# A change to a kernel

A Trainium2 kernel in raw Bass. Each change is traced through the code before it is run; then its result is given, and at the end why.

## The inputs

From the reference program:

~~~python
D_MODEL = 2048
BATCH = 1
SEQ = 256
DEPTH = 1
N_BRANCH = 4
BRANCH_W = 1024
POOL_W = BRANCH_W
POOL_WINDOWS = (2, 4, 8, 16)
POOL_GROUPS = len(POOL_WINDOWS)
POOL_GW = POOL_W // POOL_GROUPS
SGU_W = BRANCH_W
SGU_HEADS = 8
SGU_HD = SGU_W // SGU_HEADS
CHUNK = 128
N_Q_HEADS = 16
N_KV_HEADS = 2
Q_PER_KV = N_Q_HEADS // N_KV_HEADS
HEAD_DIM = 64
ATTN_W = N_Q_HEADS * HEAD_DIM
KV_W = N_KV_HEADS * HEAD_DIM
WINDOW = 128
BLOCK = 128
NUM_BUCKETS = 32
MAX_DISTANCE = 128
CONV_W = BRANCH_W
CONV_K = 31
ALPHA = (2 * DEPTH) ** 0.25
BETA = (8 * DEPTH) ** -0.25
LN_EPS = 1e-5
IN_SPLITS = (POOL_W, POOL_W,
             SGU_W, SGU_W, SGU_W,
             ATTN_W, KV_W, KV_W, ATTN_W,
             2 * CONV_W, CONV_W,
             N_BRANCH * D_MODEL)
D_IN = sum(IN_SPLITS)
SPLIT_POINTS = [int(p) for p in np.cumsum(IN_SPLITS)[:-1]]
GRID_W = 64
CTX_LEN = 256
HEAD_DIM_2 = 128
N_GROUPS = 4
HEADS_PER_GROUP = D_MODEL // (N_GROUPS * HEAD_DIM_2)
Q_BLOCK = 128
def setup_inputs(seed=0):
    out = dict(first_inputs(seed))
    for name, value in second_inputs(seed + 1).items():
        if name != "x":
            out[name + "_2"] = value
    return out
def setup_inputs(seed=0):
    import zlib
    import numpy as np
    out = dict(_drawn_inputs(seed))
    spreads = {}
    factors = {'pool_scale': 6.865,
     'sgu_ln_g': 8.0,
     'sgu_ln_b': 8.0,
     'sgu_b': 5.784,
     'attn_sinks': 8.0,
     'rel_bias': 6.721,
     'conv_b': 8.0,
     'conv_ln_g': 8.0,
     'conv_ln_b': 8.0,
     'g_attn_2': 8.0,
     'g_ffn_2': 4.424,
     'na_rpb_2': 8.0,
     'gqa_gq_2': 8.0,
     'gqa_gk_2': 8.0,
     'mla_gq_2': 8.0,
     'mla_gkv_2': 8.0,
     'diff_lq1_2': 3.697,
     'diff_lk1_2': 3.157,
     'diff_lq2_2': 5.384,
     'diff_lk2_2': 8.0,
     'diff_gsub_2': 8.0,
     'g_final_2': 2.735}
    for name, (base, spread) in spreads.items():
        noise = np.random.default_rng([zlib.crc32(name.encode()), seed]).standard_normal(out[name].shape)
        drawn = base * np.exp(spread * noise) if base else spread * noise
        out[name] = jnp.asarray(drawn.astype(out[name].dtype))
    for name, factor in factors.items():
        out[name] = (out[name] * factor).astype(out[name].dtype)
    return out
~~~

## The kernel

This version passes the check below. Parts that the changes do not touch are left out, as marked.

~~~python
import math
from contextlib import ExitStack
import numpy as np
import concourse.bass as bass
from concourse import mybir
F32 = mybir.dt.float32
F32R = mybir.dt.float32r
ALU = mybir.AluOpType
ACT = mybir.ActivationFunctionType
AX = mybir.AxisListType.X
BASE = 16512
KB = 1024
# ... lines 13 to 21 left out
XT, CT, ALL = (0, 1), (2, 3), (0, 1, 2, 3)
class Marks:
    def __init__(self):
        self.value, self.count, self.seen = {}, {}, set()
    def inc(self, sem, *key, by=1):
        n = self.count.get(id(sem), 0) + by
        self.count[id(sem)] = n
        assert key not in self.seen, key
        self.seen.add(key)
        assert self.value.get(key, (sem, n)) == (sem, n), key
        self.value[key] = (sem, n)
        return sem, by
# ... lines 34 to 43 left out
        self.eng, self.marks, self.dry, self.upto = eng, marks, dry, {}
    def wait_ge(self, *key):
        if self.dry:
            return
        sem, n = self.marks.value[key]
        if self.upto.get(id(sem), 0) < n:
            self.upto[id(sem)] = n
            self.eng.wait_ge(sem, n)
# ... lines 52 to 75 left out
        row, col = (t // 64).astype(np.float32), (t % 64).astype(np.float32)
# ... lines 77 to 84 left out
def flat(ap):
    return ap.rearrange("p a b -> p (a b)")
def f32(ap):
    return ap.bitcast(F32)
class Strip:
    def __init__(self, name, src, kts, ncols, stat, tbs, evac):
        self.name, self.src, self.kts, self.ncols = name, src, kts, ncols
        self.stat, self.tbs, self.evac = stat, tbs, evac
def program(nc, I, out):
    ctx = ExitStack()
    with ctx:
        sems = {}
        def S(name):
            if name not in sems:
                sems[name] = ctx.enter_context(nc.semaphore(name))
            return sems[name]
        def at(name, off, shape, dt=F32):
            assert off % 32 == 0
            return nc.alloc_sbuf_tensor_at(name, shape, dt, offset=BASE + off)
# ... lines 104 to 110 left out
        oFY = o; o += 16 * KB
        oMG = o; o += 16 * KB
        oR1 = o; o += 26 * KB
# ... lines 114 to 123 left out
        sg = at("sg", oSG, [128, 2, 512])
        acc = at("acc", oAC, [128, 2, 512])
        small_at = [oSM]
        def small(name, shape, dt=F32):
            n = 4
            for s in shape[1:]:
                n *= s
            t = at(name, small_at[0], shape, dt)
# ... lines 132 to 138 stand in the diff
        rope_off = small_at[0]
        ropeA = small("ropeA", [128, 2, 2, 128])
# ... lines 141 to 146 left out
        rs = small("rs", [128, 24])
# ... lines 148 to 153 left out
        acx = small("acx", [128, 2, 16])
# ... lines 155 to 158 left out
        scr_x1 = dram("scr_x1", [128, 2, 2048])
# ... lines 160 to 185 left out
        glT = at("glT", oR1 + 8 * KB, [128, 8, 286])
        d_o = at("d_o", oR1, [128, 8, 256])
# ... lines 188 to 200 left out
        x1 = at("x1", oR2, [128, 2, 2048])
        lnr = [at("lnr0", oS1, [128, 2048]), at("lnr1", oSW, [128, 2048])]
        hch = at("hch", oFY, [128, 16, 256], F32R)
# ... lines 204 to 211 stand in the diff
        rt = at("rt", oR1 + 24 * KB, [128, 512])
        pps = [at("pp", oR1 + 20 * KB, [128, 2, 512]), at("ppb", oS1, [128, 2, 512])]
# ... lines 214 to 220 left out
        gq_q = at("gq_q", M1, [128, 2, 4, 128])
# ... lines 222 to 238 left out
        x2 = at("x2", oMG, [128, 2, 2048])
        gta = at("gta", oSW, [128, 2, 512])
        x2p = at("x2p", M0, [128, 2, 2048])
        sqj = at("sqj", oFY + 2 * KB, [128, 2, 512])
        gst = at("gst", oEX, [16, 2, 128])
        fh, fl = at("fh", oFX, [128, 16, 256], F32R), at("fl", oFX + 16 * KB, [128, 16, 256], F32R)
# ... lines 245 to 251 stand in the diff
        gfx = at("gfx", oSG, [128, 2, 512])
        gfy = at("gfy", oFX, [128, 2, 2048])
        col, rows_of, r = {}, [], 0
        for name, src, n in (("c", I["c_2"].rearrange("a (r p) -> (a r) p", p=128), 16),
                             ("cc", I["c_ctx_2"].rearrange("(r p) -> r p", p=128), 16),
                             ("ga", I["g_attn_2"].rearrange("a (r p) -> (a r) p", p=128), 16),
                             ("gf", I["g_ffn_2"].rearrange("a (r p) -> (a r) p", p=128), 16),
                             ("cb", I["conv_b"].rearrange("a (r p) -> (a r) p", p=128), 8),
                             ("sb", I["sgu_b"][0], 8),
# ... lines 261 to 266 left out
        def pcol(name, k=0, n=1):
            return par[:, col[name] + k:col[name] + k + n]
        strips, by_name = [], {}
        def strip(name, src, kts, ncols, stat, tbs, evac, need=(), ktneed=None):
# ... lines 271 to 324 left out
        def win2(name, c0, n, tbs, evac, ktneed=None):
            strip(name, W2[:, c0:c0 + n], range(16), n, st2, tbs, evac, ktneed=ktneed)
        CTN = (("hcT", 1, 7), ("sq1", 1))
        win2("nkc", 512, 512, CT, ("copy", lambda tb: flat(na_k[:, tb, :, :]), CTN), lambda kt, tb: ("hcl", 1, kt // 2))
        win2("nvc", 1024, 512, CT, ("copy", lambda tb: na_v[:, tb, :], ()))
        win2("nq", 0, 512, XT, ("copy", lambda tb: flat(na_q[:, tb, :, :]), (("hxT", 7),)),
# ... lines 331 to 337 stand in the diff
        win2("dfk", 3904, 512, ALL, ("copy", lambda tb: flat(df_k[:, tb, :, :]), (("pv", "gq", 2), ("pv", "gq", 3))))
        win2("dfq", 3392, 512, XT, ("copy", lambda tb: flat(df_q[:, tb, :, :]), ()))
# ... lines 340 to 400 left out
        E = {s.name: s.end for s in strips}
        main_bank, k = {}, 0
        prior = {}
# ... lines 404 to 432 left out
        slots = [(0, 1) if len(rows) == 2 else (p % 2,) for p, (_, rows, _) in enumerate(pieces)]
# ... lines 434 to 445 left out
        B = {}
# ... lines 447 to 456 left out
        B["glT"] = [E["dg1"] + 2 + f // 2 for f in range(8)]
# ... lines 458 to 464 stand in the diff
        B["qk"] = [E["q1"] + 2 + f for f in range(5)]
        B["heads"] = [E["cg1"] + 6 + 10 * g for g in range(4)]
        B["yC"] = [E["bD3"] + 1 + f for f in range(4)]
# ... lines 468 to 474 stand in the diff
        B["gq"] = [E["gkv"] + 10, E["gkv"] + 12, E["gkv"] + 15, E["gkv"] + 17]
# ... lines 476 to 489 left out
        M = Marks()
        bank_of, sum_beat = {}, {}
        def side(*key):
            return banks[bank_of.get(key, 4)]
        def main_ps(s, tb):
            return banks[main_bank[s.name, tb]][:, 0:s.ncols]
        M = Marks()
        bank_of = {}
        def side(*key):
            return banks[bank_of.get(key, 4)]
# ... lines 500 to 527 left out
        def pool(eng, dry):
            W = Waits(eng, M, dry)
            beat = [0]
            def until(b):
                while beat[0] < b:
                    yield
            def power(t, n, *key):
                W.wait_ge("var", *key)
                eng.tensor_tensor(t, t, mhalf[:, 0:n], ALU.pow).then_inc(*M.inc(S("rstd"), "rstd", *key))
# ... lines 537 to 657 left out
            def na_bias():
                for h in range(4):
# ... lines 660 to 666 stand in the diff
                        W.wait_ge("biased", h - 2, 1)
                    for r in range(4):
                        src = bass.AP(tensor=scr_na.tensor, offset=(h * 15 + 7 - r) * 128 + 63,
                                      ap=[[60 * 128 - 1, 64], [128, 4], [1, 64]])
                        eng.dma_start(nab[n][(r % 2) * 64:(r % 2) * 64 + 64, r // 2, :, :], src) \
                            .then_inc(*M.inc(S(f"nab_in{n}"), "nab", h, r, by=16))
# ... lines 673 to 691 left out
                        power(sx[:, 10 + x:11 + x], 1, "df", h, x)
# ... lines 693 to 699 stand in the diff
                    yield from until(B["gT"][r] + 1)
                    W.wait_ge("gst", r)
                    eng.dma_start(scr_gate[r].rearrange("(c p) -> c p", p=128), gst[:, r, :]) \
                        .then_inc(*M.inc(S("gate_out"), "gate", r, by=16))
# ... lines 704 to 739 left out
        def act(eng, dry):
# ... lines 741 to 743 left out
            def until(b):
                while beat[0] < b:
                    yield
            def copy(dst, src):
                return eng.activation(dst, src, ACT.Copy)
# ... lines 749 to 859 left out
            def qk1():
                for k in range(5):
                    yield from until(B["qk"][k] + 1)
                    for i in range(2):
                        f = 2 * k + i
                        W.wait_ge("qkT", f)
                        dst = q_n[:, :, f, :] if f < 8 else kd[:, :, f - 8, :, :].rearrange("p t a b -> p t (a b)")
                        copy(dst, side("qkT", f)[:, 0:256].rearrange("p (t c) -> p t c", t=2)) \
                            .then_inc(*M.inc(S("qk1"), "qk", f))
            def heads1(g):
# ... lines 870 to 874 left out
                for bq in range(2):
                    for hh in range(4):
                        p = pb[:, hh, 0:128] if bq == 0 else pb[:, hh, 128:384]
                        n = 4 * bq + hh
                        eng.activation(p, p, ACT.Exp, bias=sx[:, 1, n:n + 1], scale=1.0,
                                       accum_out=sx[:, 2, n:n + 1]).then_inc(*M.inc(S("exp1"), "exp1", g, bq, hh))
# ... lines 881 to 887 stand in the diff
                            W.wait_ge("pv1", 0, g)
                        elif g >= 2:
                            W.wait_ge("pv1", 1, g - 2)
                        elif u == 0:
                            W.wait_ge("yT", "D", 3)
# ... lines 893 to 909 stand in the diff
                    W.wait_ge("ctn", tb)
                    if tb:
# ... lines 912 to 919 stand in the diff
                for tb in range(2):
                    yield from until(B["x1"] + 3 + 2 * tb)
                    W.wait_ge("x1", tb)
# ... lines 923 to 930 stand in the diff
                    n, r = len(src), src[0].shape[1]
                    W.wait_ge("T", key, i)
                    copy(dst, side("T", key, i)[0:r, 0:n * 128].rearrange("p (t c) -> p t c", t=n)) \
                        .then_inc(*M.inc(S("heads_T"), "Tc", key, i))
            def attend(c, h, b, scale, dst, bias=False):
# ... lines 936 to 939 left out
                for x in range(2):
                    src = pp[:, x, :] if bias else side("lg", c, h, x)[:, :]
# ... lines 942 to 986 left out
            def diff(h):
                b, u = B["df"][h], h % 2
                pp, pT, sx = pps[u], pTs[u], sm5[:, u, :]
                for x in range(2):
                    yield from until(b + 1 + 2 * x)
                    W.wait_ge("neg", "df", h, x)
                    for i in range(2):
                        eng.activation(pp[:, i, :], side("lg", "df", h, x, i)[:, :], ACT.Exp, bias=sx[:, 2 + i:3 + i],
                                       scale=0.125, accum_out=sx[:, 4 + i:5 + i]) \
# ... lines 996 to 1014 left out
            def ot_high():
                for h in range(8):
                    yield from until(B["ot"][h])
                    W.wait_ge("acc", "dfv", 3)
# ... lines 1019 to 1032 stand in the diff
                    W.wait_ge("rstd", "rms3", tb)
                    W.wait_ge("gx", 1, tb)
# ... lines 1035 to 1092 left out
        def dve(eng, dry):
# ... lines 1094 to 1097 left out
            def until(b):
                while beat[0] < b:
                    yield
# ... lines 1101 to 1108 left out
            def ada(p, x, l):
                two = len(pieces[p][1])
# ... lines 1111 to 1129 left out
            def ada_end(p):
                yield from until(sum_beat[p] + 1)
# ... lines 1132 to 1140 stand in the diff
                def ev(ins, step="ev"):
# ... lines 1142 to 1311 left out
            def sgu():
                for k in range(4):
                    tb, hp = k // 2, k % 2
# ... lines 1315 to 1322 left out
            def conv():
# ... lines 1324 to 1326 left out
                eng.memset(glT[:, :, 0:30], 0.0).then_inc(*M.inc(S("conv_zero"), "conv_zero"))
# ... lines 1328 to 1330 left out
                W.wait_ge("glT", 7)
                W.wait_ge("cw")
                for k in range(31):
                    for f in range(8):
# ... lines 1335 to 1350 stand in the diff
                    y = d_y[:, tb, s * 512:(s + 1) * 512]
# ... lines 1352 to 1355 left out
                    W.wait_ge("ev", f"ds{s}", tb)
                    tt(y, y, d_g[:, tb, s * 512:(s + 1) * 512], ALU.mult).then_inc(*M.inc(S("conv_out_dve"), "y_d", k))
            def heads1(g):
# ... lines 1359 to 1388 left out
                ts(sx[:, 1, :], sx[:, 0, :], -1.0, None, ALU.mult).then_inc(*M.inc(S("soft1"), "neg1", g))
# ... lines 1390 to 1392 left out
                W.wait_ge("exp1", g)
# ... lines 1394 to 1400 stand in the diff
                    ob = side("pv1", g)[:, 256 * bq:256 * bq + 256].rearrange("p (h d) -> p h d", h=4)
                    ri = sx[:, 4, 4 * bq:4 * bq + 4].unsqueeze(2).broadcast_to([128, 4, 64])
                    od = pb[:, bq, 0:256].rearrange("p (h d) -> p h d", h=4)
                    tt(od, ob, ri, ALU.mult).then_inc(*M.inc(S("soft1"), "od1", g, bq))
                for bq in range(2):
                    cg = c_g[:, bq, 256 * g:256 * g + 256]
                    W.wait_ge("od1", g, bq)
# ... lines 1408 to 1440 stand in the diff
                    W.wait_ge("mod", row, 3)
                W.wait_ge("exb_free", 4)
                for x in range(2):
                    stt(acx[:, x, :], mod[:, 1 + 2 * x, :], 1.0, pcol("ga", 0, 16), ALU.add, ALU.mult) \
                        .then_inc(*M.inc(S("acx"), "acx", x))
                for tb in range(2):
# ... lines 1447 to 1466 stand in the diff
                    W.wait_ge("stz", 3, tb)
                    eng.bn_aggr(mvz[:, tb, :], flat(stz[:, tb, :, :])).then_inc(*M.inc(S("ln_dve"), "mvz", tb))
# ... lines 1469 to 1472 left out
                for tb in range(2):
                    W.wait_ge("rstd", "ln1", tb)
                    for c in range(2):
# ... lines 1476 to 1478 left out
                        stt(x, x, mvz[:, tb, 0:1], lnr[0][:, cs], ALU.subtract, ALU.mult) \
                            .then_inc(*M.inc(S("x1"), "x1a", tb, c))
                        W.wait_ge("x1a", tb, c)
                        stt(x, x, rs[:, 2 + tb:3 + tb], lnr[1][:, cs], ALU.mult, ALU.add) \
                            .then_inc(*M.inc(S("x1"), "x1c", tb, c))
                    M.value["x1", tb] = M.value["x1c", tb, 1]
                yield from until(B["x1"] + 6)
# ... lines 1486 to 1498 stand in the diff
                s1 = cs[:, 1, 0:hd].unsqueeze(1).broadcast_to([128, g, hd])
# ... lines 1500 to 1681 left out
            def norm2():
                e = E["o3"]
                def power_in(tb):
                    W.wait_ge("sq2", 3, tb)
                    eng.tensor_reduce(rs[:, 16 + tb:17 + tb], smx[:, 0, 0, 4 * tb:4 * tb + 4], AX, ALU.add) \
# ... lines 1687 to 1706 stand in the diff
                    tt(fl[:, 4 * q:4 * q + 4, cs], sg[:, q % 2, :].rearrange("p (k c) -> p k c", k=4),
                       f32(fh[:, 4 * q:4 * q + 4, cs]), ALU.subtract).then_inc(*M.inc(S("hT_dve"), "h2l", tb, q))
# ... lines 1709 to 1711 left out
                for n in range(4):
# ... lines 1713 to 1726 stand in the diff
                            power_in(1)
            def hidden():
                for s in range(11):
                    for c in range(2):
# ... lines 1731 to 1733 left out
                        tt(flat(idl[:, kt:kt + 2, :]), side("idT", s, c)[:, :], f32(flat(idh[:, kt:kt + 2, :])),
                           ALU.subtract).then_inc(*M.inc(S("hidden_lo"), "idl", s, c))
            def final():
                for tb in XT:
# ... lines 1738 to 1743 left out
                    W.wait_ge("rstd", "rms3", tb)
                    W.wait_ge("gx", 2, tb)
                    r = rs[:, 22 + tb:23 + tb]
                    ts(gfy[:, tb, 1024:1536], gfy[:, tb, 1024:1536], r, None, ALU.mult) \
# ... lines 1748 to 1754 stand in the diff
                lo(kp)
# ... lines 1756 to 1788 left out
        def pe(eng, dry):
# ... lines 1790 to 1792 left out
            def until(b):
                while beat[0] < b:
                    yield
            def take(key, freed, last, hold=0):
                b = min(busy, key=lambda b: (busy[b], b))
                assert busy[b] <= beat[0], (key, beat[0], busy)
                busy[b] = max(last, hold)
                if b in owner:
                    W.wait_ge(*owner[b])
                owner[b] = freed
                bank_of[key] = b
                return banks[b]
            def mm(dst, l, r, start=True, stop=True):
                return eng.matmul(dst, l, r, start=start, stop=stop)
            def tr(dst, src):
                n = src.shape[0]
                return eng.transpose(dst, src, ident[0:n, 0:n])
# ... lines 1810 to 1915 left out
            def sgu():
                for j in range(4):
                    tb, hp = j // 2, j % 2
# ... lines 1919 to 1926 left out
            def conv():
                for f in range(8):
                    yield from until(B["glT"][f])
                    ps = take(("glT", f), ("glc", f), B["glT"][f] + 1)
                    W.wait_ge("ev", "dg1", 1)
                    for tb in range(2):
                        ins = tr(ps[:, tb * 128:(tb + 1) * 128], d_n[:, tb, f * 128:(f + 1) * 128])
                    ins.then_inc(*M.inc(S("side"), "glT", f))
                for j in range(4):
# ... lines 1936 to 1942 stand in the diff
            def qk1():
# ... lines 1944 to 1952 left out
            def heads1(g):
                u, b = g % 2, B["heads"][g]
                pb, pt = pbs[u], pts[u]
                for hp in range(2):
                    yield from until(b + hp)
                    for i in range(2):
# ... lines 1959 to 1964 left out
                        mm(ps[:, 128:384], q_n[off:off + 64, 1, fb, :],
# ... lines 1966 to 1982 stand in the diff
                        vk = slice(kv * 64, kv * 64 + 64)
                        o1, o2 = bo[:, hh * 64:hh * 64 + 64], bo[:, 256 + hh * 64:256 + hh * 64 + 64]
                        W.wait_ge("pt1", g, hp, i)
                        mm(o1, pt[:, i, 0:128], vv[:, 0, vk])
# ... lines 1987 to 1993 stand in the diff
                    ps = take((key + "T", *kp_key, kp), (freed, *kp_key, kp), b[kp] + 1)
                    for e in ready:
                        W.wait_ge(*e)
# ... lines 1997 to 2015 stand in the diff
                    yield from until(b + i // 2)
                    ps = take(("T", key, i), ("Tc", key, i), b + 1 + i // 2)
# ... lines 2018 to 2021 left out
                    ins.then_inc(*M.inc(S("side"), "T", key, i))
# ... lines 2023 to 2066 left out
            def diff(h):
# ... lines 2068 to 2084 left out
                bo = take(("dfo", h), ("dfc", h), b + 6)
# ... lines 2086 to 2098 left out
            def gates():
                for r in range(2):
                    row = 6 + r
                    yield from until(B["gT"][r])
                    ps = take(("gT", r), ("gst", r), B["gT"][r] + 1)
                    for n in range(4):
                        W.wait_ge("mod", row, n)
# ... lines 2106 to 2120 stand in the diff
                    for c in range(2):
                        yield from until(E[f"fu{s}"] + 1 + c)
                        ps = take(("idT", s, c), ("idl", s, c), E[f"fu{s}"] + 2 + c)
                        W.wait_ge("ev", f"fu{s}", 1)
# ... lines 2125 to 2130 left out
            chains = [small_start(), mixer(), rows_T(("yT", "A"), B["yA"], a_in, ("yl", "A"), ("grp", 3)), sgu(),
# ... lines 2132 to 2141 stand in the diff
                      *[attend("na", h, B["na"][h], lambda x, h=h: [(na_q[:, x, h, :], na_k[:, :, h, :])],
# ... lines 2143 to 2216 left out
~~~

## The check

Each version is built for the chip and then run in the instruction-level simulator with its race detector on. The run must end, and the outputs must be finite and agree with the reference within bounds. A version can fail by a data race, a semaphore race, a deadlock, NaN or inf, wrong values, a read of memory that it has not written, or a refusal by the build. The simulator fills memory that was never written with NaN and refuses most reads of bytes that still belong to an earlier tile.

## Change 1, to the kernel above

~~~diff
--- before.py
+++ after.py
@@ -132,7 +132,6 @@
             small_at[0] += -(-n // 32) * 32
             return t
         ident = small("ident", [128, 128])
-        ones = small("ones", [128, 128])
         par = small("par", [128, 112])
         mod = small("mod", [128, 8, 16])
         brow = small("brow", [128, 512])
@@ -204,8 +203,6 @@
         hcl = at("hcl", oFY + 16 * KB, [128, 16, 256], F32R)
         ctn = at("ctn", oR1, [128, 2048])
         sqt = at("sqt", oR1 + 8 * KB, [128, 2048])
-        dgc = at("dgc", oR1 + 16 * KB, [128, 128])
-        dgx = at("dgx", oR1, [128, 2, 128])
         hxh, hxl = mh, ml
         ot = at("ot", oSW, [128, 8, 256])
         nab = [at(f"nab{i}", oR2 + (12 + 2 * i) * KB, [128, 2, 4, 64]) for i in range(2)]
@@ -245,7 +242,6 @@
         sil = at("sil", oFY, [128, 2, 512])
         hn = at("hn", oFY + 4 * KB, [128, 2, 512])
         gtf = at("gtf", oFY + 8 * KB, [128, 4, 512])
-        dgf = at("dgf", oFY, [128, 2, 128])
         idh = at("idh", oR1, [128, 24, 256], F32R)
         idl = at("idl", oR1 + 24 * KB, [128, 24, 256], F32R)
         gfin = at("gfin", oS1, [128, 2048])
@@ -331,7 +327,7 @@
              lambda kt, tb: ("hxl", kt // 2))
         win2("nk", 512, 512, XT, ("copy", lambda tb: flat(na_k[:, tb, :, :]), ()))
         win2("nv", 1024, 512, XT, ("copy", lambda tb: na_v[:, tb, :], ()))
-        win2("gq", 1536, 512, XT, ("copy", lambda tb: flat(gq_q[:, tb, :, :]), (("scr_x1",),)))
+        win2("gq", 1536, 512, XT, ("copy", lambda tb: flat(gq_q[:, tb, :, :]), (("scr_x1", 1), ("x1s", 1))))
         win2("gkv", 2048, 512, ALL, ("copy", lambda tb: flat(gq_kv[:, tb, :, :]), ()))
         win2("mlq", 2560, 512, XT, ("copy", lambda tb: ml_q[:, tb, :], (("pv", "na", 2), ("pv", "na", 3))))
         win2("mlc", 3072, 320, ALL, ("copy", lambda tb: ml_c[:, tb, :], ()))
@@ -458,7 +454,7 @@
         B["taps"] = E["dg1"] + 7
         TAPS = 2.25
         B["cb"] = B["taps"] + int(248 / TAPS) + 1
-        B["dy"] = [B["cb"] + 6 + f for f in range(4)]
+        B["dy"] = [B["cb"] + 4 + f for f in range(4)]
         B["ln_d"] = B["dy"][3] + 2
         B["swish"] = [B["ln_d"] + 10 + f for f in range(4)]
         B["yD"] = [B["swish"][3] + 4 + f for f in range(4)]
@@ -468,7 +464,7 @@
         B["mT"] = [E["gC3"] + 1 + f // 2 for f in range(6)] + [E["bC3"] + 2, E["bC3"] + 3]
         B["hc"] = [E["bC3"] + 6, E["bC3"] + 18]
         B["x1"] = E["wo3"] + 1
-        B["hx"] = [E["wo3"] + 10 + k for k in range(8)]
+        B["hx"] = [E["wo3"] + 11 + k for k in range(8)]
         B["naT"] = E["nq"] + 4, E["nk"] + 3
         B["na"] = [E["nv"] + 3 + 3 * h for h in range(4)]
         B["gqT"] = E["gq"] + 5, E["gkv"] + 8
@@ -660,7 +656,7 @@
                     yield from until(B["na"][h] - 4 if h < 2 else B["na"][h - 2] + 2)
                     n = h % 2
                     if h < 2:
-                        W.wait_ge("scr_x1")
+                        W.wait_ge("scr_x1", 1)
                         W.wait_ge("hxT", 7)
                         W.wait_ge("scr_na", 1)
                     else:
@@ -693,7 +689,7 @@
             def out2():
                 yield from until(E["o0"])
                 W.wait_ge("pv", "ml", 3)
-                W.wait_ge("scr_x1")
+                W.wait_ge("scr_x1", 1)
                 eng.dma_start(x2[:, :, :], scr_x1).then_inc(*M.inc(S("x2_in"), "x2", by=16))
             def gates():
                 for r in range(2):
@@ -881,7 +877,7 @@
                 W.wait_ge("sink1", g)
                 eng.activation(sx[:, 3, :], sx[:, 3, :], ACT.Exp).then_inc(*M.inc(S("exp1"), "exp1", g))
                 for hp in range(2):
-                    yield from until(b + 5 + hp)
+                    yield from until(b + 6 + hp)
                     for i in range(2):
                         W.wait_ge("pT1", g, hp, i)
                         if hp:
@@ -893,17 +889,29 @@
                         else:
                             W.wait_ge("sgu", 3)
                         copy(pt[:, i, :], side("pT1", g, hp, i)[:, 0:384]).then_inc(*M.inc(S("pT1"), "pt1", g, hp, i))
-            def hT_high(key, b, hi_, w, *free):
+            def affine(dst, src, key, kt, Ac, Bc):
+                n = src.shape[1] // 4 if key[0] == "h2t" else src.shape[1] // 2
+                for k in range(src.shape[1] // n):
+                    ins = eng.activation(dst[:, k * n:(k + 1) * n], src[:, k * n:(k + 1) * n], ACT.Identity,
+                                         bias=Bc[:, kt + k:kt + k + 1], scale=Ac[:, kt + k:kt + k + 1])
+                ins.then_inc(*M.inc(S("hT_aff"), *key))
+            def hT_high(key, b, Ac, Bc, hi_, w, *free):
+                c0, n = w[1], w[2]
                 for kp in range(8):
                     yield from until(b[kp] + 1)
                     if kp == 0:
                         for k in free:
                             W.wait_ge(*k)
-                    g = kp % 2
+                    else:
+                        W.wait_ge(key + "h", *w[0], kp - 1)
+                    if kp >= 2:
+                        W.wait_ge(key + "l", *w[0], kp - 2)
+                    g = sg[:, kp % 2, 0:2 * n]
+                    W.wait_ge(key + "T", *w[0], kp)
+                    affine(g, side(key + "T", *w[0], kp)[:, 0:2 * n], (key + "t", *w[0], kp), 2 * kp, Ac, Bc)
                     W.wait_ge(key + "t", *w[0], kp)
-                    c0, n = w[1], w[2]
-                    copy(hi_[:, 2 * kp:2 * kp + 2, c0:c0 + n],
-                         sg[:, g, 0:2 * n].rearrange("p (k c) -> p k c", k=2)).then_inc(*M.inc(S("hT_hi"), key + "h", *w[0], kp))
+                    copy(hi_[:, 2 * kp:2 * kp + 2, c0:c0 + n], g.rearrange("p (k c) -> p k c", k=2)) \
+                        .then_inc(*M.inc(S("hT_hi"), key + "h", *w[0], kp))
             def context():
                 for tb in range(2):
                     yield from until(B["hc"][tb])
@@ -912,8 +920,14 @@
                         W.wait_ge("var", "hc", 0)
                     eng.activation(sqt[:, :], ctn[:, :], ACT.Square, accum_out=rs[:, 1:2]) \
                         .then_inc(*M.inc(S("squares"), "csq", tb))
-                    yield from hT_high("hc", [B["hc"][tb] + 4 + k for k in range(8)], hch, ((tb,), tb * 128, 128),
-                                       ("mT", 7), ("acc", "bC3", 1))
+                    yield from until(B["hc"][tb] + 2)
+                    W.wait_ge("rstd", "hc", tb)
+                    W.wait_ge("csq", tb)
+                    eng.activation(ctn[:, :], ctn[:, :], ACT.Copy, scale=rs[:, 2:3]).then_inc(*M.inc(S("scaled"), "ctns", tb))
+                    yield from hT_high("hc", [B["hc"][tb] + 4 + k for k in range(8)], acx[:, 1, :], mod[:, 2, :], hch,
+                                       ((tb,), tb * 128, 128), ("mT", 7), ("acc", "bC3", 1), ("acx", 1),
+                                       ("ev", "bC3", 0), ("ev", "bC3", 1),
+                                       *((("hcl", 0, 6), ("hcl", 0, 7)) if tb else ()))
             def norm1():
                 yield from until(B["x1"])
                 yield from until(B["x1"] + 2)
@@ -923,8 +937,16 @@
                     W.wait_ge(*(("sq1", 0) if tb else ("csq", 1)))
                     eng.activation(sqt[:, :], x1[:, tb, :], ACT.Square, accum_out=rs[:, 4 + tb:5 + tb]) \
                         .then_inc(*M.inc(S("squares"), "sq1", tb))
-                eng.dma_start(scr_x1, x1[:, :, :]).then_inc(*M.inc(S("scr_x1"), "scr_x1", by=16))
-                yield from hT_high("hx", B["hx"], hxh, ((), 0, 256), ("acc", "wo3", 1))
+                    eng.dma_start(scr_x1[:, tb, :], x1[:, tb, :]).then_inc(*M.inc(S(f"scr_x1{tb}"), "scr_x1", tb, by=16))
+                for tb in range(2):
+                    yield from until(B["x1"] + 7 + 2 * tb)
+                    W.wait_ge("rstd", "rms1", tb)
+                    W.wait_ge("sq1", tb)
+                    W.wait_ge("scr_x1", tb)
+                    eng.activation(x1[:, tb, :], x1[:, tb, :], ACT.Copy, scale=rs[:, 6 + tb:7 + tb]) \
+                        .then_inc(*M.inc(S("scaled"), "x1s", tb))
+                yield from hT_high("hx", B["hx"], acx[:, 0, :], mod[:, 0, :], hxh, ((), 0, 256), ("acc", "wo3", 1),
+                                   ("acx", 0), ("hcl", 1, 6), ("hcl", 1, 7))
             def in_place(key, b, blocks):
                 for i, (src, dst) in enumerate(blocks):
                     yield from until(b + 1 + i // 2)
@@ -1019,14 +1041,39 @@
                     W.wait_ge("o", "na" if h < 4 else "gq", h % 4)
                     copy(oh[:, h, :], ot[:, h, :]).then_inc(*M.inc(S("oT_hi"), "oTh", h))
             def norm2():
-                for tb in XT:
-                    for q in range(4):
-                        yield from until(B["h2"][tb] + 1 + q // 2)
-                        W.wait_ge("acc", "o3", 1)
-                        W.wait_ge("h2t", tb, q)
-                        copy(fh[:, 4 * q:4 * q + 4, tb * 128:(tb + 1) * 128],
-                             sg[:, q % 2, :].rearrange("p (k c) -> p k c", k=4)) \
-                            .then_inc(*M.inc(S("hT_hi"), "h2h", tb, q))
+                e = E["o3"]
+                def scale(tb):
+                    W.wait_ge("rstd", "rms2", tb)
+                    W.wait_ge("ev0", "o3", tb)
+                    for n in range(4):
+                        ks = slice(n * 512, n * 512 + 512)
+                        eng.activation(x2p[:, tb, ks], x2[:, tb, ks], ACT.Copy, scale=rs[:, 18 + tb:19 + tb]) \
+                            .then_inc(*M.inc(S("scaled"), "x2s", tb, n))
+                def quarter(tb, q):
+                    g = sg[:, q % 2, :]
+                    W.wait_ge("acf")
+                    W.wait_ge("ev", "o3", tb)
+                    if (tb, q) >= (0, 2):
+                        W.wait_ge("h2l", *divmod(4 * tb + q - 2, 4))
+                    W.wait_ge("h2T", tb, q)
+                    affine(g, side("h2T", tb, q)[:, :], ("h2t", tb, q), 4 * q, acx[:, 0, :], mod[:, 4, :])
+                    W.wait_ge("acc", "o3", 1)
+                    W.wait_ge("h2t", tb, q)
+                    copy(fh[:, 4 * q:4 * q + 4, tb * 128:(tb + 1) * 128], g.rearrange("p (k c) -> p k c", k=4)) \
+                        .then_inc(*M.inc(S("hT_hi"), "h2h", tb, q))
+                yield from until(e)
+                scale(0)
+                quarter(0, 0)
+                quarter(0, 1)
+                yield from until(e + 1)
+                quarter(0, 2)
+                quarter(0, 3)
+                yield from until(e + 2)
+                scale(1)
+                for h in range(2):
+                    yield from until(e + 3 + h)
+                    quarter(1, 2 * h)
+                    quarter(1, 2 * h + 1)
             def final():
                 for tb in XT:
                     yield from until(closed["wd13", tb] + 1)
@@ -1132,9 +1179,10 @@
                 _, rows, n = pieces[p]
                 W.wait_ge("ada_sum", p)
                 for m, row in enumerate(rows):
-                    eng.tensor_copy(mod[:, row, 4 * n:4 * n + 4], side("ada_sum", p)[:, 4 * m:4 * m + 4]) \
+                    eng.tensor_reduce(mod[:, row, 4 * n:4 * n + 4],
+                                      side("ada_sum", p, m)[:, :].rearrange("p (q t) -> p q t", q=4), AX, ALU.add) \
                         .then_inc(*M.inc(S("mod"), "mod", row, n))
-                M.value["mods", p] = M.value["mod", rows[-1], n]
+                    M.value["mods", p, m] = M.value["mod", row, n]
             def evacuate(s, tb):
                 kind, n, ps = s.evac[0], s.ncols, main_ps(s, tb)
                 g = sg[:, tb % 2, 0:n]
@@ -1335,16 +1383,12 @@
                         yield from until(B["taps"] + int((8 * k + f) / TAPS))
                         w, d = cw[:, f, k:k + 1], d_o[:, f, :]
                         if k == 0:
-                            ins = ts(d, glT[:, f, k:k + 256], w, None, ALU.mult)
+                            ins = ts(d, glT[:, f, k:k + 256], w, pcol("cb", f), ALU.mult, ALU.add)
                         else:
                             W.wait_ge("tap", k - 1, f)
                             ins = stt(d, glT[:, f, k:k + 256], w, d, ALU.mult, ALU.add)
                         ins.then_inc(*M.inc(S("conv_taps"), "tap", k, f))
                 M.value["taps",] = M.value["tap", 30, 7]
-                yield from until(B["cb"])
-                for f in range(8):
-                    W.wait_ge("tap", 30, f)
-                    ts(d_o[:, f, :], d_o[:, f, :], pcol("cb", f), None, ALU.add).then_inc(*M.inc(S("conv_taps"), "cb", f))
                 for k in range(4):
                     yield from until(B["swish"][k] + 1)
                     tb, s = k // 2, k % 2
@@ -1394,7 +1438,7 @@
                 tt(sx[:, 2, :], sx[:, 2, :], sx[:, 3, :], ALU.add).then_inc(*M.inc(S("soft1"), "sum1", g))
                 W.wait_ge("sum1", g)
                 eng.reciprocal(sx[:, 4, :], sx[:, 2, :]).then_inc(*M.inc(S("soft1"), "rec1", g))
-                yield from until(b + 7)
+                yield from until(b + 9)
                 W.wait_ge("rec1", g)
                 W.wait_ge("pv1", 1, g)
                 for bq in range(2):
@@ -1408,33 +1452,16 @@
                     W.wait_ge("ev", "cg1", 1)
                     ins = tt(cg, cg, pb[:, bq, 0:256], ALU.mult)
                 ins.then_inc(*M.inc(S("soft1"), "out1", g))
-            def hT(key, b, Ac, Bc, hi_, lo_, w, *free):
-                for kp in range(9):
-                    if kp < 8:
-                        yield from until(b[kp] + 1)
-                        if kp == 0:
-                            for e in free:
-                                W.wait_ge(*e)
-                        if kp >= 2:
-                            W.wait_ge(key + "l", *w[0], kp - 2)
-                        W.wait_ge(key + "T", *w[0], kp)
-                        n = w[2]
-                        for k in range(2):
-                            kt = 2 * kp + k
-                            ins = ts(sg[:, kp % 2, k * n:(k + 1) * n], side(key + "T", *w[0], kp)[:, k * n:(k + 1) * n],
-                                     Ac[:, kt:kt + 1], Bc[:, kt:kt + 1], ALU.mult, ALU.add)
-                        ins.then_inc(*M.inc(S("hT_dve"), key + "t", *w[0], kp))
-                    if kp:
-                        q = kp - 1
-                        W.wait_ge(key + "h", *w[0], q)
-                        c0, n = w[1], w[2]
-                        tt(lo_[:, 2 * q:2 * q + 2, c0:c0 + n], sg[:, q % 2, 0:2 * n].rearrange("p (k c) -> p k c", k=2),
-                           f32(hi_[:, 2 * q:2 * q + 2, c0:c0 + n]), ALU.subtract) \
-                            .then_inc(*M.inc(S("hT_dve"), key + "l", *w[0], q))
+            def hT_low(key, b, hi_, lo_, w):
+                c0, n = w[1], w[2]
+                for kp in range(8):
+                    yield from until(b[kp] + 2)
+                    W.wait_ge(key + "h", *w[0], kp)
+                    tt(lo_[:, 2 * kp:2 * kp + 2, c0:c0 + n], sg[:, kp % 2, 0:2 * n].rearrange("p (k c) -> p k c", k=2),
+                       f32(hi_[:, 2 * kp:2 * kp + 2, c0:c0 + n]), ALU.subtract) \
+                        .then_inc(*M.inc(S("hT_dve"), key + "l", *w[0], kp))
             def variance(src, n, div, eps, dst, *key):
                 ts(dst, src, 1.0 / div, eps, ALU.mult, ALU.add).then_inc(*M.inc(S("var"), "var", *key))
-            def diagonal(dst, r, *key):
-                ts(dst, ident[:, :], r, None, ALU.mult).then_inc(*M.inc(S("diag"), "diag", *key))
             def context():
                 yield from until(B["hc"][0])
                 for row in range(4):
@@ -1447,20 +1474,9 @@
                     yield from until(B["hc"][tb])
                     W.wait_ge("csq", tb)
                     if tb:
-                        W.wait_ge("diag", "hc", 0)
+                        W.wait_ge("ctns", 0)
                     variance(rs[:, 1:2], 1, 2048, EPS_RMS, rs[:, 2:3], "hc", tb)
-                    yield from until(B["hc"][tb] + 1)
-                    W.wait_ge("rstd", "hc", tb)
-                    if tb:
-                        W.wait_ge("hcT", 0, 7)
-                    else:
-                        W.wait_ge("out1", 3)
-                        W.wait_ge("pT1", 3, 1, 1)
-                        W.wait_ge("pT1", 2, 1, 1)
-                    diagonal(dgc[:, :], rs[:, 2:3], "hc", tb)
-                    yield from hT("hc", [B["hc"][tb] + 4 + k for k in range(8)], acx[:, 1, :], mod[:, 2, :], hch, hcl,
-                                  ((tb,), tb * 128, 128), ("acx", 1), ("ev", "bC3", 0), ("ev", "bC3", 1),
-                                  *((("hcl", 0, 7),) if tb else ()))
+                    yield from hT_low("hc", [B["hc"][tb] + 4 + k for k in range(8)], hch, hcl, ((tb,), tb * 128, 128))
             def norm1():
                 yield from until(B["x1"])
                 for tb in range(2):
@@ -1486,13 +1502,7 @@
                 for tb in range(2):
                     W.wait_ge("sq1", tb)
                     variance(rs[:, 4 + tb:5 + tb], 1, 2048, EPS_RMS, rs[:, 6 + tb:7 + tb], "rms1", tb)
-                yield from until(B["x1"] + 7)
-                W.wait_ge("hcT", 1, 7)
-                for tb in range(2):
-                    W.wait_ge("rstd", "rms1", tb)
-                    diagonal(dgx[:, tb, :], rs[:, 6 + tb:7 + tb], "rms1", tb)
-                yield from hT("hx", B["hx"], acx[:, 0, :], mod[:, 0, :], hxh, hxl,
-                              ((), 0, 256), ("hcl", 1, 7), ("hcl", 1, 6))
+                yield from hT_low("hx", B["hx"], hxh, hxl, ((), 0, 256))
             def rope(x, cs, d, key, *ready):
                 g, hd = x.shape[1], d // 2
                 tmp = rt[:, 0:g * d].rearrange("p (g d) -> p g d", g=g)
@@ -1687,20 +1697,6 @@
                         .then_inc(*M.inc(S("norm_dve"), "sum2", tb))
                     W.wait_ge("sum2", tb)
                     variance(rs[:, 16 + tb:17 + tb], 1, 2048, EPS_RMS, rs[:, 18 + tb:19 + tb], "rms2", tb)
-                def diag(tb):
-                    W.wait_ge("rstd", "rms2", tb)
-                    diagonal(dgf[:, tb, :], rs[:, 18 + tb:19 + tb], "rms2", tb)
-                def quarter(tb, q):
-                    W.wait_ge("acf")
-                    W.wait_ge("ev", "o3", 1)
-                    if (tb, q) >= (0, 2):
-                        W.wait_ge("h2l", *divmod(4 * tb + q - 2, 4))
-                    W.wait_ge("h2T", tb, q)
-                    for k in range(4):
-                        kt, ks = 4 * q + k, slice(k * 128, (k + 1) * 128)
-                        ins = ts(sg[:, q % 2, ks], side("h2T", tb, q)[:, ks], acx[:, 0, kt:kt + 1], mod[:, 4, kt:kt + 1],
-                                 ALU.mult, ALU.add)
-                    ins.then_inc(*M.inc(S("hT_dve"), "h2t", tb, q))
                 def low_quarter(tb, q):
                     cs = slice(tb * 128, (tb + 1) * 128)
                     W.wait_ge("h2h", tb, q)
@@ -1713,14 +1709,9 @@
                     W.wait_ge("mod", 4, n)
                     W.wait_ge("mod", 5, n)
                 stt(acx[:, 0, :], mod[:, 5, :], 1.0, pcol("gf", 0, 16), ALU.add, ALU.mult).then_inc(*M.inc(S("acx"), "acf"))
-                diag(0)
                 for tb in XT:
                     for h in range(2):
                         yield from until(B["h2"][tb] + 1 + h)
-                        if (tb, h) == (0, 1):
-                            diag(1)
-                        quarter(tb, 2 * h)
-                        quarter(tb, 2 * h + 1)
                         low_quarter(tb, 2 * h)
                         low_quarter(tb, 2 * h + 1)
                         if (tb, h) == (0, 0):
@@ -1748,7 +1739,6 @@
                         .then_inc(*M.inc(S("result"), "scaled3", tb))
                     stt(gfy[:, tb, 1536:2048], x2[:, tb, 1536:2048], r, gfin[:, 1536:2048], ALU.mult, ALU.mult) \
                         .then_inc(*M.inc(S("result"), "result", tb, 1))
-            eng.memset(ones[:, :], 1.0).then_inc(*M.inc(S("ones"), "ones"))
             eng.memset(mhalf[:, :], -0.5).then_inc(*M.inc(S("ones"), "half"))
             for kp in range(4):
                 xT(kp)
@@ -1936,7 +1926,7 @@
                     tb, fp = j // 2, j % 2
                     yield from until(B["dy"][j])
                     ps = take(("dyT", j), ("dyc", j), B["dy"][j] + 1)
-                    W.wait_ge("cb", 7)
+                    W.wait_ge("taps")
                     for f in range(4):
                         ins = tr(ps[:, f * 128:(f + 1) * 128], d_o[:, 4 * fp + f, tb * 128:(tb + 1) * 128])
                     ins.then_inc(*M.inc(S("side"), "dyT", j))
@@ -1966,17 +1956,17 @@
                            kd[off:off + 64, :, kv, :, :].rearrange("p t a b -> p t (a b)")) \
                             .then_inc(*M.inc(S("side"), "lg1", g, hp, i))
                 for hp in range(2):
-                    yield from until(b + 4 + hp)
+                    yield from until(b + 5 + hp)
                     W.wait_ge("exp1", g)
                     for i in range(2):
-                        ps = take(("pT1", g, hp, i), ("pt1", g, hp, i), b + 5 + hp)
+                        ps = take(("pT1", g, hp, i), ("pt1", g, hp, i), b + 6 + 2 * hp)
                         for c in range(3):
                             ins = tr(ps[:, c * 128:(c + 1) * 128], pb[:, 2 * hp + i, c * 128:(c + 1) * 128])
                         ins.then_inc(*M.inc(S("side"), "pT1", g, hp, i))
                 for hp in range(2):
-                    yield from until(b + 5 + hp)
+                    yield from until(b + 7 + hp)
                     if hp == 0:
-                        bo = take(("pv1", g), ("od1", g, 1), b + 7)
+                        bo = take(("pv1", g), ("od1", g, 1), b + 9)
                     for i in range(2):
                         hh = 2 * hp + i
                         kv = (4 * g + hh) // 8
@@ -1987,7 +1977,7 @@
                         mm(o2, pt[:, i, 128:256], vv[:, 0, vk], True, False)
                         ins = mm(o2, pt[:, i, 256:384], vv[:, 1, vk], False, True)
                     ins.then_inc(*M.inc(S("side"), "pv1", hp, g))
-            def scaled_T(key, b, kp_key, freed, src, dg, tbs, *ready):
+            def scaled_T(key, b, kp_key, freed, src, tbs, *ready):
                 nb = len(tbs)
                 for kp in range(8):
                     yield from until(b[kp])
@@ -1997,19 +1987,17 @@
                     for k in range(2):
                         for x, tb in enumerate(tbs):
                             kt = 2 * kp + k
-                            ins = mm(ps[:, (nb * k + x) * 128:(nb * k + x + 1) * 128], src(tb)[:, kt * 128:(kt + 1) * 128],
-                                     dg(tb))
+                            ins = tr(ps[:, (nb * k + x) * 128:(nb * k + x + 1) * 128], src(tb)[:, kt * 128:(kt + 1) * 128])
                     ins.then_inc(*M.inc(S("side"), key + "T", *kp_key, kp))
             def h2_T():
                 for tb in XT:
                     yield from until(B["h2"][tb])
                     for q in range(4):
                         ps = take(("h2T", tb, q), ("h2t", tb, q), B["h2"][tb] + 1 + q // 2)
-                        W.wait_ge("diag", "rms2", tb)
-                        W.wait_ge("ev", "o3", tb)
+                        W.wait_ge("x2s", tb, q)
                         for k in range(4):
                             kt = 4 * q + k
-                            ins = mm(ps[:, k * 128:(k + 1) * 128], x2[:, tb, kt * 128:(kt + 1) * 128], dgf[:, tb, :])
+                            ins = tr(ps[:, k * 128:(k + 1) * 128], x2p[:, tb, kt * 128:(kt + 1) * 128])
                         ins.then_inc(*M.inc(S("side"), "h2T", tb, q))
             def in_place(key, b, blocks, *ready):
                 for i, src in enumerate(blocks):
@@ -2106,15 +2094,15 @@
                     tr(ps[0:16, 0:128], mod[:, row, :]).then_inc(*M.inc(S("side"), "gT", r))
             def ada_sum(p):
                 yield from until(ada_beat[p] + 4)
-                while min(busy.values()) > beat[0]:
+                two = len(slots[p])
+                while sorted(busy.values())[two - 1] > beat[0]:
                     yield
-                two = len(slots[p])
                 sum_beat[p] = beat[0]
-                ps = take(("ada_sum", p), ("mods", p), beat[0] + 1)
                 W.wait_ge("ada", p, 15, two - 1)
                 for m in range(two):
+                    ps = take(("ada_sum", p, m), ("mods", p, m), beat[0] + 1)
                     for q in range(4):
-                        ins = mm(ps[:, 4 * m + q:4 * m + q + 1], acc[:, slots[p][m], q * 128:(q + 1) * 128], ones[:, 0:1])
+                        ins = tr(ps[:, q * 128:(q + 1) * 128], acc[:, slots[p][m], q * 128:(q + 1) * 128])
                 ins.then_inc(*M.inc(S("side"), "ada_sum", p))
             def hidden():
                 for s in range(11):
@@ -2132,10 +2120,9 @@
                       rows_T(("yT", "B"), B["yB"], u_n, ("yl", "B"), ("sgu_out", 3)), conv(),
                       rows_T(("yT", "D"), B["yD"], d_y, ("yl", "D"), ("y_d", 3)), qk1(), *[heads1(g) for g in range(4)],
                       rows_T(("yT", "C"), B["yC"], c_g, ("yl", "C"), ("out1", 3), ("out1", 2)), merged_T(),
-                      *[scaled_T("hc", [B["hc"][tb] + 4 + k for k in range(8)], (tb,), "hct", lambda t: ctn,
-                                 lambda t: dgc[:, :], (0,), ("diag", "hc", tb), ("ctn", tb)) for tb in range(2)],
-                      scaled_T("hx", B["hx"], (), "hxt", lambda tb: x1[:, tb, :],
-                               lambda tb: dgx[:, tb, :], XT, ("diag", "rms1", 1), ("x1", 1)),
+                      *[scaled_T("hc", [B["hc"][tb] + 4 + k for k in range(8)], (tb,), "hct", lambda t: ctn, (0,),
+                                 ("ctns", tb)) for tb in range(2)],
+                      scaled_T("hx", B["hx"], (), "hxt", lambda tb: x1[:, tb, :], XT, ("x1s", 1)),
                       in_place("naq", B["naT"][0], [[na_q[:, tb, h, :] for tb in XT] for h in range(4)], ("ea", "nq", 1)),
                       in_place("nak", B["naT"][1], [[na_k[:, tb, h, :] for tb in ALL] for h in range(4)],
                                ("ea", "nk", 1), ("ea", "nkc", 3)),
~~~

### Trace

1. Hunks in order.
- `ones` is removed from the small area, and `dgc`, `dgx`, `dgf` lose their names.
- The `gq` strip waits `("scr_x1", 1)` and `("x1s", 1)`.
- `B["dy"]` moves from cb+6 to cb+4, and `B["hx"]` from wo3+10 to wo3+11.
- `na_bias` and `out2` wait `("scr_x1", 1)`.
- `heads1` beats shift on act, dve and pe.
- New `affine`, and `hT_high` takes over the first `sg` write on ScalarE.
- `context` scales `ctn` in place; `norm1` scales `x1` in place and splits the `scr_x1` DMA.
- `norm2` moves scale and affine to ScalarE, using `x2p`.
- `ada_end` reduces transposed banks. The conv bias is fused into tap 0.
- DVE keeps only `hT_low` and `low_quarter`. PE replaces diagonal matmuls by `tr`. `ada_sum` takes one bank per row.

2. `ada_sum`. The old form was acc slice transposed times ones, giving partition j the sum over i of acc[i, q*128+j]. The new `tr` puts acc[i, q*128+j] at ps[j, q*128+i], and `tensor_reduce` over t of `"p (q t) -> p q t"`, q=4, gives [128,4] into `mod[:, row, 4*n:4*n+4]`. The value is the same. Each bank holds 512 fp32, exactly 2 KiB. DVE has one PSUM input and an SBUF output, which is legal.

3. Banks for two=2. The guard `sorted(busy.values())[two - 1] > beat[0]` leaves two banks free. The first `take` sets its busy to beat+1, and the second picks the other. Only the last `ins` increments, after both banks are filled; the Trainium skill's TensorE page says matmuls complete in program order. DVE waits `("ada_sum", p)` before row 0. The freed keys `("mods", p, 0)` and `("mods", p, 1)` are set inside the loop, one per row, so each bank has its own owner.

4. Is `ones` still wanted? The printed readers were only in `ada_sum`, and that is gone. The "ones" semaphore still carries "half", now at 1, and `Marks` recomputes that count. No printed wait names "ones".

5. Conv. Tap 0 computes glT*w + cb with two fp32 [128,1] scalars, which share a dtype as VectorE requires. Taps 1 to 30 add to it, so the sum is unchanged. PE waits `("taps",)`, an alias of tap (30,7), the last of 248 increments on that semaphore. The last tap sits at taps+int(247/2.25)=taps+109, cb is taps+111, and dy starts at taps+115. That is later than the last tap, so PE does not wait for work of a later beat. The loader of the "cb" columns lies in lines left out.

6. heads1, group g with base b. PE does pT1 hp0 at b+5 and hp1 at b+6; act copies at b+6 and b+7; pv1 runs at b+7 and b+8; DVE reads at b+9. Could a cycle form? Act's hp=1 copy waits `("pv1", 0, g)`, issued by PE at b+7. That in turn waits `("pt1", g, 0, i)` from act at b+6, which needs pT1 hp0 at b+5. PE pv1 hp1 at b+8 needs pt1 hp1. The pT1 hp1 banks stay busy to b+8, so no take at b+7 waits for a copy that itself needs pv1 hp0. The pv1 bank is busy to b+9 and the next group starts at b+10. The chain goes forward only.

7. `affine` shapes. Context: w[2]=128, src is 256 wide, n=128, two trips, kt and kt+1. hx: src is 512, n=256, two trips. h2t: src is 512, n=128, four trips. Bias and scale are [128,1] slices. `scale*in+bias` equals the old mult and add. PSUM input to ScalarE is legal.

8. Context tb=0. DMA, `csq`, variance, rstd, then `ctns` multiplies `ctn` by `rs[:, 2:3]`; PE waits `("ctns", 0)`. The tb=1 variance overwrites `rs[:, 2:3]` only after `ctns 0`. Scaling rows and then transposing equals multiplying by the diagonal. The guard for reloading `ctn` is in left-out lines; it protected the same PE reads before.

9. `sg` slots in hT_high. kp=0 waits ev bC3 0 and 1, or hcl 0,6 and 0,7, or hcl 1,6 and 1,7. kp=1 writes slot 1, covered by the same list. kp=2 waits `"l"` of kp=0, the last reader of slot 0, and kp=7 waits l of 5. DVE low waits `"h"`, which follows `"t"`. The hi copy waits `"t"` on its own engine, so the same-engine read after write is covered.

10. norm1. `sq1` reads x1[tb], then the DMA to `scr_x1[:, tb, :]` uses its own semaphore per tb. `x1s` waits rstd, sq1 and `("scr_x1", tb)`, so the saved copy is unscaled. `out2` waits only half 1: is half 0 ordered? Act waits scr_x1 0 before it issues x1s 0 and hence x1s 1. hxT needs x1s 1, and the later attention chain to pv ml 3 passes through it. `nab` at oR2+12 KB and +14 KB lies in the x1[1] bytes (8 to 16 KB); `na_bias` still waits hxT 7. Both are ordered.

11. Beats. `x1s 1` is issued at x1+9 = wo3+10, and PE's hx starts at wo3+11. Variances are at x1+6, which is before that. No inversion.

12. norm2 and `x2p`. Act writes x2p[tb] after rstd rms2 tb and `("ev0", "o3", tb)`. The name "ev0" would come from `ev(ins, step=...)`, whose calls are left out. `x2` keeps its unscaled values for the residual. PE waits `("x2s", tb, q)`, and quarter q reads columns 512q to 512q+511, exactly block q.

13. `quarter(0, 1)` writes `sg[:, 1]` and now waits `("ev", "o3", 0)`, where the old code waited `("ev", "o3", 1)`. `evacuate` uses `g = sg[:, tb % 2, 0:n]`, so the o3 tb=1 evacuation may use slot 1. What orders them? Act also waits `("acf",)`, a DVE instruction issued in DVE's norm2. If DVE evacuates o3 tb=1 before acf, the strict FIFO places it earlier. The beats of both are in left-out lines, so this stays the open risk; printed lines neither show nor exclude an overlap.

14. Cycle check in norm2. Act scale(1) waits rstd rms2 1, from DVE `power_in(1)` in branch (0,0), after low quarters (0,0) and (0,1). Those need h2h 0,0 and 0,1, issued by act at e before scale(1). Act quarter (0,2) waits h2l 0,0 and (1,0) waits h2l 0,2; DVE issues both before its tb=1 half. PE tb=0 needs x2s 0 only. Forward only.

15. Weighing. Formulas, shapes, freed keys and PE banks agree. The riskiest new access is ScalarE's write of `sg[:, 1]` in `quarter(0, 1)`. It is closed by `W.wait_ge("acf")` if that DVE instruction follows the o3 evacuation, which is the likely arrangement. No fault is shown by a printed line. The forecast is a pass, with a data race as the main alternative.

Verdict before the run: it passes the check (chance of passing: 66 in 100).

### Result

The version failed with a data race.

~~~text
RaceCondition: Single-core race (core 0)
WRITE(sg_52) without proper synchronization with prior op READ(sg_52) which is DVE instruction #1892, but this WRITE is only synchronized with DVE instructions through #1887.
Prior Instruction I-9810 : DVE TensorTensor wait:S[evac_dve]>=111 out=[dt.float32@x2_151_set+3584:[[4096, 128], [1, 512]]] in=[dt.float32@x2_151_set+3584:[[4096, 128], [1, 512]], dt.float32@sg_52_set+512:[[1024, 128], [1, 512]]] op=AluOpType.add  update:S[evac_dve]++1
Current Instruction I-4913 : ACT Activation wait:S[side]>=296 out=[dt.float32@sg_52_set+512:[[1024, 128], [1, 128]]] in=[dt.float32@pb5_set:[[512, 128], [1, 128]], dt.float32@mod_56_set+68:[[128, 128], [1, 1]], dt.float32@acx_72_set+4:[[32, 128], [1, 1]], 0] func=ActivationFunctionType.Identity 
~~~

## Trying a fix

Step 13 found it: sg_52 offset 512 is slot 1, mod offset 68 is row 4, kt 4, so ACT's write is quarter(0, 1). DVE #1892 reads that slot while adding into x2 offset 3584, o3 tb=1. acf and the other waits reach only #1887.

~~~diff
--- before.py
+++ after.py
@@ -1053,5 +1053,5 @@
                     g = sg[:, q % 2, :]
                     W.wait_ge("acf")
-                    W.wait_ge("ev", "o3", tb)
+                    W.wait_ge("ev", "o3", q % 2)
                     if (tb, q) >= (0, 2):
                         W.wait_ge("h2l", *divmod(4 * tb + q - 2, 4))
~~~

quarter(0, 1) now waits for the o3 tb=1 evacuation, the last evacuation reader of slot 1; later quarters inherit both waits or follow h2l. The old DVE code waited for that evacuation before its first quarter, so it likely precedes the low quarters and closes no cycle. What stays is a hidden fault, such as an earlier user of the x2p bytes for tb=1 or a late beat in norm2. Chance of passing: 77 in 100.

The patched version passed the check.

The run confirms that the slot 1 wait was the missing one; the patched version was not run on a chip. The patch cures the fault and keeps the whole change. It gives up only the overlap of `quarter(0, 1)` with the o3 evacuation of tb = 1. A wait on `("ev", "o3", 1)` just before the call `quarter(0, 1)` would be another place. The try's view of where that evacuation falls in DVE's order rests partly on left-out lines, as its "likely" says.

## Why change 1 failed

The rule, from the code and the message, is that a slot may be rewritten only once its last read is ordered before the write. Where the reader is on another engine, that takes a wait, direct or through a chain of waits, that covers the read.

Before the change, `quarter` ran on DVE, the reader's own engine, and waited for `("ev", "o3", 1)`, so both slots had been read before the first affine write.

A chip could be harmed (not run): the Trainium skill's architecture overview calls unsynchronised access by independent engines a real hazard, and DVE could add the affine result into `x2`.

The trace in hindsight. Step 13 reached the right write and the right missing wait, then left it as an open risk. Step 15 closed it with "`W.wait_ge("acf")` if that DVE instruction follows the o3 evacuation, which is the likely arrangement". That order was assumed, and the message shows that the wait does not cover the read.

The printed code gave the assumption no support. The diff replaced a wait that named block 1 with one that named `tb`, while the slot index stayed `q % 2`. In DVE's `norm2`, no printed wait before `acf` is on the evacuation of tb = 1. The change lets `quarter(0, 0)` and `quarter(0, 1)` run beside that evacuation. No printed wait was shown to close slot 1 for q = 1, so a race deserved more weight than a pass.

To carry over. When work on a two-slot buffer moves to another engine, compare the slot index of each write with the index in its wait: here `q % 2` chose the slot and `tb` chose the wait. A wait on some other instruction of the reader's engine helps only if that instruction is shown to come after the read.
